# A change to a kernel

A Trainium2 kernel in Tile. Each change is traced through the code before it is run; then its result is given, and at the end why.

## The inputs

From the reference program:

~~~python
D_MODEL = 1024
BATCH = 1
SEQ = 2048
DEPTH = 1
DEC_BATCH = 1
DEC_SEQ = 64
PAST_LEN = 512
CHUNK = 64
D_MIX = D_MODEL
SSM_WIDTH = D_MIX // 2
SSM_GROUP = 16
SSM_GROUPS = SSM_WIDTH // SSM_GROUP
SSM_STATE = 64
SSM_BLOCK = 128
ATTN_WIDTH = D_MIX - SSM_WIDTH
HEAD_DIM = 64
N_HEADS = ATTN_WIDTH // HEAD_DIM
Q_BLOCK = 128
ATTN_SCALE = HEAD_DIM ** -0.5
NORM_EPS = 1e-6
IN_WIDTH = 2 * SSM_WIDTH + 4 * ATTN_WIDTH + N_HEADS
IN_SPLITS = [SSM_WIDTH, 2 * SSM_WIDTH, 2 * SSM_WIDTH + ATTN_WIDTH, 2 * SSM_WIDTH + 2 * ATTN_WIDTH,
             2 * SSM_WIDTH + 3 * ATTN_WIDTH, 2 * SSM_WIDTH + 4 * ATTN_WIDTH]
kernel_name = 'hymba_s5_fox_stream_step'
~~~

The reference program's inputs, by name, type and shape:

~~~text
x_prompt: float32 [1, 2048, 1024]
x_sample: float32 [1, 64, 1024]
cache_k: float32 [1, 1, 512, 8, 64]
cache_v: float32 [1, 1, 512, 8, 64]
cache_logf: float32 [1, 1, 512, 8]
state_ssm_re: float32 [1, 1, 32, 64]
state_ssm_im: float32 [1, 1, 32, 64]
c_prompt: float32 [1, 1024]
c_sample: float32 [1, 1024]
w_ada: float32 [1, 1024, 3072]
b_ada: float32 [1, 3072]
norm_g: float32 [1, 1024]
w_in: float32 [1, 1024, 3080]
b_f: float32 [1, 8]
q_norm_g: float32 [1, 64]
k_norm_g: float32 [1, 64]
ssm_log_dt: float32 [1, 32]
ssm_a_re: float32 [1, 32, 64]
ssm_a_im: float32 [1, 32, 64]
ssm_b_re: float32 [1, 32, 64, 16]
ssm_b_im: float32 [1, 32, 64, 16]
ssm_c_re: float32 [1, 32, 16, 64]
ssm_c_im: float32 [1, 32, 16, 64]
ssm_d: float32 [1, 32, 16]
w_glu: float32 [1, 512, 512]
b_glu: float32 [1, 512]
w_out: float32 [1, 1024, 1024]
~~~

## The kernel

This version passes the check below. Parts that the changes do not touch are left out, as marked.

~~~python
import math
from contextlib import ExitStack, contextmanager
from types import SimpleNamespace
import concourse.bass as bass
import concourse.tile as tile
from concourse import mybir
F32 = mybir.dt.float32
F32R = mybir.dt.float32r
BF16 = mybir.dt.bfloat16
AF = mybir.ActivationFunctionType
ALU = mybir.AluOpType
AX = mybir.AxisListType
PSUM = bass.MemoryType.PSUM
DRAM = bass.MemoryType.DRAM
P = 128
D = 1024
KT = D // P
SEQ = 2048
# ... lines 19 to 21 left out
G = 32
NS = 64
PG = 16
SW = 512
# ... lines 26 to 31 left out
TC = 8
NCH = SEQ // TC
NCS = DEC // TC
CW = NCH + NCS
# ... lines 36 to 46 left out
R_S5K = (150.5, 170.75)
R_S5W = (170.75, 182)
R_S5U = (182, 200)
R_GLU = (110.25, 172.25)
R_AUP = (172.25, 200)
R_ALO = (0, 110.25)
# ... lines 53 to 58 stand in the diff
        self.segs, self.used = [], []
        self.add(segs)
        self.bufs = bufs
        self.rings = {}
    def again(self, key, shape, dtype):
        size, i, slots, made = self.rings[key]
        at, n = slots[(i - 1) % len(slots)], math.prod(shape[1:]) * 4
        if (at, n, dtype) not in made:
            made[at, n, dtype] = self.nc.alloc_sbuf_tensor_at(
                "%s_%d_%d" % (key, at, len(made)), [P, math.prod(shape[1:])], dtype, offset=SBUF + at).ap()
        return shaped(made[at, n, dtype], shape, dtype)
    def add(self, segs):
        self.segs += [[int(1024 * a), int(1024 * b)] for a, b in segs]
    def join(self):
        old, self.segs = sorted(x for x in self.segs if x[1] > x[0]), []
        for a, b in old:
            if self.segs and self.segs[-1][1] == a:
                self.segs[-1][1] = b
            else:
                self.segs.append([a, b])
    def fill(self, first, last):
        self.segs = []
        at = int(1024 * first)
        for a, b in sorted(self.used) + [(int(1024 * last), 0)]:
            if a > at:
                self.segs.append([at, a])
            at = b
    def take(self, n):
        for s in self.segs:
            if s[1] - s[0] >= n:
                s[0] += n
                self.used.append((s[0] - n, s[0]))
                return s[0] - n
        raise ValueError("region too small for %d bytes: %s" % (n, self.segs))
    def room(self, n):
        return sum((s[1] - s[0]) // n for s in self.segs)
    def ring(self, tag, size, bufs):
        self.rings.setdefault(tag, [size, 0, [], {}])[2].extend(self.take(size) for _ in range(bufs))
    def tile(self, shape, dtype, name=None, tag=None, bufs=None):
        n = math.prod(shape[1:]) * (2 if dtype == BF16 else 4)
        key = tag or name
        if key not in self.rings:
            self.ring(key, -(-n // 32) * 32, bufs or self.bufs)
        size, i, slots, made = self.rings[key]
        self.rings[key][1] += 1
        assert n <= size
        at = slots[i % len(slots)]
        if (at, n, dtype) not in made:
            made[at, n, dtype] = self.nc.alloc_sbuf_tensor_at(
                "%s_%d_%d" % (key, at, len(made)), [P, math.prod(shape[1:])], dtype, offset=SBUF + at).ap()
        return shaped(made[at, n, dtype], shape, dtype)
    def at(self, key, at, shape, dtype):
        n = math.prod(shape[1:]) * 4
        made = self.rings.setdefault(("at", key), [0, 0, [], {}])[3]
        if (at, n, dtype) not in made:
            made[at, n, dtype] = self.nc.alloc_sbuf_tensor_at(
                "%s_%d_%d" % (key, at, len(made)), [P, math.prod(shape[1:])], dtype, offset=SBUF + at).ap()
        return shaped(made[at, n, dtype], shape, dtype)
# ... lines 117 to 130 left out
class Banks:
    def __init__(self, mem, *banks):
        self.banks = [mem[b] for b in banks]
    def tile(self, shape, dtype, name=None, tag=None):
        t = self.hold()
        self.free(t)
        return shaped(t[:, :math.prod(shape[1:])], shape, dtype)
    def hold(self):
        return self.banks.pop(0)
    def free(self, t):
        self.banks.append(t)
def shaped(t, shape, dtype):
    if t.dtype != dtype:
        t = t.bitcast(dtype)
    t = t[:shape[0]]
    if len(shape) > 2:
        names = ["d%d" % i for i in range(len(shape) - 1)]
        t = t.rearrange("p (%s) -> p %s" % (" ".join(names), " ".join(names)),
                        **{m: v for m, v in zip(names, shape[1:])})
    return t
def Step(tc, a, o, ctx):
    nc = tc.nc
    nosync = mybir.DependencyInfo(mybir.DependencyClass.NoSync, mybir.DependencyReason.DATA)
    S, PL = nc.scalar, nc.gpsimd
    V, PE = Chain(tc, nc.vector, nosync), Chain(tc, nc.tensor, nosync)
    def pool(name, bufs=1, space=None, es=ctx, **kw):
        if space is not None:
            kw["space"] = space
        return es.enter_context(tc.tile_pool(name=name, bufs=bufs, **kw))
    def bc(ap, shape):
        return ap.to_broadcast(shape)
    def padd(out, x, y, op=ALU.add):
        PL.tensor_tensor(out, x, y, op=op)
    def pmul(out, x, y):
        padd(out, x, y, ALU.mult)
# ... lines 166 to 180 left out
    dram = pool("dram", 1, DRAM)
    u_d = dram.tile([TC, SW, CW], F32, name="u_d")
    q_d = dram.tile([NT, SW], F32, name="q_d")
    z_d = dram.tile([D, TC, CW], F32, name="z_d")
    ys_d = dram.tile([TC, SW, CW], F32, name="ys_d")
    ma_d = dram.tile([SW, TC, CW], F32, name="ma_d")
    ms_d = dram.tile([SW, TC, CW], F32, name="ms_d")
    gt_d = dram.tile([2, D], F32, name="gt_d")
# ... lines 189 to 195 stand in the diff
    cst = Region(nc, R_CST)
    def banks(es, name, n, w=512):
        return [pool("%s%d" % (name, i), 1, PSUM, es).tile([P, w], F32, name="%s%d" % (name, i)) for i in range(n)]
    psum = banks(ctx, "bank", 2)
    ident = cst.tile([P, P], F32, name="ident")
    PL.memset(ident, 0.0)
    PL.affine_select(out=ident, in_=ident, compare_op=ALU.not_equal, fill=1.0, base=0,
                     pattern=[[-1, P]], channel_multiplier=1)
    identr = cst.tile([P, P], F32R, name="identr")
    V.tensor_copy(identr, ident)
# ... lines 206 to 211 left out
    sel = [cst.tile([P, P], BF16, name="sel%d" % i) for i in range(4)]
# ... lines 213 to 219 left out
    kg = cst.tile([P, HD], F32, name="kg")
    qg = cst.tile([P, HD], F32, name="qg")
    bfb = cst.tile([P, H], F32, name="bfb")
    def params():
        nc.sync.dma_start(bfb, a["b_f"][0].partition_broadcast(P))
        nc.sync.dma_start(kg, a["k_norm_g"][0].partition_broadcast(P))
# ... lines 226 to 232 stand in the diff
            for h in range(2):
                PL.affine_select(out=x[:, h], in_=x[:, h], compare_op=ALU.not_equal, fill=1.0,
                                 base=-64 * h - (0 if low else -64), pattern=[[-1, P]], channel_multiplier=1)
                if row is not None:
                    y = x[:, h, :64] if low else x[:, h, 64:]
                    PL.affine_select(out=y, in_=y, compare_op=ALU.not_equal, fill=0.0, base=-64 * h - row,
                                     pattern=[[0, 64]], channel_multiplier=1)
                    y = x[:, h, 64:] if low else x[:, h, :64]
                    PL.affine_select(out=y, in_=y, compare_op=ALU.not_equal, fill=1.0, base=-64 * h - row,
                                     pattern=[[0, 64]], channel_multiplier=1)
                V.tensor_copy(sel[i][64 * h:64 * h + 64], x[64 * h:64 * h + 64, h])
        for i, sign in enumerate((1, 1, -1, -1)):
            x = tmp.tile([P, 2, 64], F32, name="tri")
            V.memset(x, 0.0)
            for h in range(2):
                PL.affine_select(out=x[:, h], in_=x[:, h], compare_op=ALU.is_ge, fill=NEG, base=64 * h * sign,
                                 pattern=[[sign, 64]], channel_multiplier=-sign)
                if i in (0, 3):
                    PL.affine_select(out=x[:, h], in_=x[:, h], compare_op=ALU.not_equal, fill=NEG,
                                     base=-64 * h - (0 if i == 0 else 63), pattern=[[0, 64]], channel_multiplier=1)
                V.tensor_copy(tri[64 * h:64 * h + 64, i], x[64 * h:64 * h + 64, h])
# ... lines 254 to 257 left out
    mcol = cst.tile([P, 52], F32, name="mcol")
    gsc = cst.tile([P, KT, 2], F32, name="gsc")
    shf = cst.tile([P, KT, 2], F32, name="shf")
# ... lines 261 to 264 left out
    def split(x, hi, lo, eh=None, el=None, keep=False):
        eh = eh or S
        if eh is V:
            V.tensor_copy(hi, x)
        else:
            i = S.copy(hi, x)
            if keep:
                tc.keep_in_program_order(i)
        if el is V:
            V.tensor_tensor(lo, x, hi, op=ALU.subtract)
        else:
            padd(lo, x, hi, ALU.subtract)
    def rsq(out, ss, n):
        V.tensor_scalar(out, ss, 1.0 / n, EPS, op0=ALU.mult, op1=ALU.add)
        PL.tensor_tensor(out, out, bc(mhalf[:out.shape[0]], list(out.shape)), op=ALU.pow)
    def table(name, *funcs):
        seen = [i for i in nc.cur_bb.bb.instructions if isinstance(i, mybir.InstActivation) and i.func in funcs]
        load = S.preload_act_table_set(name)
        for i in seen:
            tc.add_manual_dep(load.ins, i.name, nosync)
        tables.append(load.ins)
# ... lines 286 to 299 left out
    def mm3(ps, ah, al, bh, bl, first, last):
        PE.matmul(ps, ah, bh, start=first, stop=False)
        PE.matmul(ps, ah, bl, start=False, stop=False)
        PE.matmul(ps, al, bh, start=False, stop=last)
    return SimpleNamespace(**locals())
class Ada:
    def __init__(self, e):
# ... lines 307 to 314 stand in the diff
        nc.sync.dma_start(rows[8:16], a["c_sample"].rearrange("o (k p) -> (o k) p", p=P))
        nc.sync.dma_start(rows[16:24], a["norm_g"].rearrange("o (k p) -> (o k) p", p=P))
        nc.sync.dma_start(rows[24:48], a["b_ada"].rearrange("o (k p) -> (o k) p", p=P))
        nc.sync.dma_start(rows[48:52], a["b_glu"].rearrange("o (k p) -> (o k) p", p=P))
        self.brow = sb.tile([2, D], F32, name="brow")
        nc.sync.dma_start(self.brow, a["b_ada"][0, 2 * D:3 * D].partition_broadcast(2))
        pt = self.ps.tile([P, 512], F32, name="pt")
        PE.transpose(pt[:, :P], rows, e.ident)
        V.tensor_copy(e.mcol, pt[:, :52])
        V.tensor_scalar(e.hbg, e.mcol[:, 48:52], 0.5, None, op0=ALU.mult)
        th = sb.tile([P, 16], F32, name="th")
        S.activation(th, e.mcol[:, 0:16], AF.Tanh, scale=0.5)
        sg = sb.tile([P, 16], F32, name="sg")
        V.tensor_scalar(sg, th, 0.5, 0.5, op0=ALU.mult, op1=ALU.add)
        self.cT = sb.tile([P, KT, 32], F32, name="cT")
# ... lines 330 to 372 stand in the diff
            V.tensor_tensor(gt, pt[:2], self.brow[:, cs], op=ALU.add)
# ... lines 374 to 384 stand in the diff
        self.ht = Region(e.nc)
        self.hs = ([0, 512], [36, 512]), ([16, 640], [52, 576])
        self.dec = Region(e.nc, (70, 72), bufs=1)
        self.wp = Region(e.nc, R_WP)
# ... lines 389 to 398 stand in the diff
        if g == 3:
            t.append((16, DEC, 1))
        return t
    def parts(self, g):
        return tuple(self.ht.at("h%d" % i, 1024 * at, [P, KT, w], F32R) for i, (at, w) in enumerate(self.hs[g % 2]))
    def load(self, g, i0):
        e = self.e
        xs = self.normed[g, i0] = []
        for i, r, s in self.tiles(g)[i0:i0 + 2]:
            x = self.xp.tile([P, D], F32, tag="x", name="x", bufs=4)
            e.nc.sync.dma_start(x[:r], e.rows(e.x_s if s else e.x_p, i))
            xs.append((x, r))
    def scale(self, g, i0, keep=False):
        e = self.e
        for x, r in self.normed[g, i0]:
# ... lines 414 to 416 left out
            if keep:
                e.tc.keep_in_program_order(q)
            e.rsq(ss[:r], ss[:r], D)
            e.V.tensor_scalar(x[:r], x[:r], ss[:r], None, op0=ALU.mult)
    def norm(self, g, steps=False):
        e = self.e
        nc, V, S, PL, PE = e.nc, e.V, e.S, e.PL, e.PE
        self.h[g] = hi, lo = self.parts(g)
        ts = self.tiles(g)
        for i0 in range(0, len(ts), 2):
            s = ts[i0][2]
            if not steps:
                if (g, i0) not in self.normed:
                    self.load(g, i0)
                self.scale(g, i0)
            xs = self.normed.pop((g, i0))
            c0 = P * i0
            w = sum(r for _, r in xs)
            for k in range(0, KT, 2):
                pt = self.pst.tile([P, 2, 256], F32, tag="tr", name="tr")
                for k2 in range(2):
                    c = 0
# ... lines 439 to 444 stand in the diff
                                 bias=e.shf[:, k + k2, s:s + 1])
                e.split(hf[:, :, :w], hi[:, k:k + 2, c0:c0 + w], lo[:, k:k + 2, c0:c0 + w], eh=V, el=V)
# ... lines 447 to 463 stand in the diff
            for c, n in cs:
                self.e.nc.sync.dma_start(st[:, :, off:off + n],
                                         self.e.w_in[P * k0:P * k0 + 512, c:c + n].rearrange("(k p) c -> p k c", p=P))
                off += n
            w.st.append(st)
        return w
    def part(self, w):
        k = len(w.hi)
        st = w.st[k // 4]
        h, l = (self.wp.tile([P, 2, 264], F32R, tag="w" + x, name="w" + x, bufs=5) for x in ("hi", "lo"))
        self.e.split(st[:, k % 4:k % 4 + 2, :w.n], h[:, :, :w.n], l[:, :, :w.n], el=self.e.V)
        w.hi += [h[:, 0], h[:, 1]]
        w.lo += [l[:, 0], l[:, 1]]
    PARTS = [("k", 1536, 0), ("k", 1792, 256), ("v", 2048, 0), ("v", 2304, 256), ("q", 1024, 0), ("q", 1280, 256),
             ("z", 512, 0), ("z", 768, 256), ("z", 2560, 512), ("z", 2816, 768)]
    def columns(self, kind, base):
        return [(base, 256)] + ([(3072, 8)] if (kind, base) == ("k", 1536) else [])
    def blocks(self, kind, row, gs, w):
        for g in gs:
            if kind in "uz":
                for c in range(2):
                    pieces = [(0, 512)] if kind == "z" else [(0, 256), (256, 256)]
                    for t0, n in [(0, 256), (256, 320)] if g == 3 else pieces:
                        yield n // 256, g, self.channels(kind, row + P * c, slice(c * P, c * P + P), g, t0, n, w)
            else:
                for i, tile in enumerate(self.tiles(g)):
                    yield 1, g, self.natural(kind, row, g, i, tile, w)
    def channels(self, kind, row, cs, g, t0, n, w):
        e = self.e
        hi, lo = self.h[g]
        t, m = 2 * g + t0 // NCH, n // NCH
        pm = self.ps.tile([P, 512], F32, tag="mm", name="mm")
        for k in range(KT):
            e.mm3(pm[:, :n], w.hi[k][:, cs], w.lo[k][:, cs], hi[:, k, t0:t0 + n], lo[:, k, t0:t0 + n], k == 0, k == KT - 1)
            if k % 2:
                yield
        if kind == "u" and n == 256:
            x = self.ev.tile([P, 256], F32, tag="ev", name="ue", bufs=4)
# ... lines 502 to 508 stand in the diff
                         pm[:, 256:n].rearrange("p (t c) -> p t c", t=TC))
                e.nc.sync.dma_start(e.u_d[:, row:row + P, NCH:].rearrange("t p c -> p t c"),
                                    x[:, 256:n].rearrange("p (t c) -> p t c", t=TC))
            return
        e.act(x[:, :n], pm[:, :n], AF.Tanh, scale=0.5)
        yield
        e.V.scalar_tensor_tensor(x[:, :n], x[:, :n], 1.0, pm[:, :n], op0=ALU.add, op1=ALU.mult)
        e.nc.sync.dma_start(e.z_d[row:row + P, t:t + m, :NCH], x[:, :m * NCH].rearrange("p (t c) -> p t c", t=m))
        if n == 320:
            e.nc.sync.dma_start(e.z_d[row:row + P, :, NCH:], x[:, 256:n].rearrange("p (t c) -> p t c", t=TC))
    def natural(self, kind, c0, g, i, tile, w):
        e = self.e
        V, S, PE = e.V, e.S, e.PE
        hi, lo = self.h[g]
        nr, r, s = tile
        n = w.n
        pm = self.ps.tile([P, 512], F32, tag="mm", name="mm")
        t = self.ev.tile([P, 256], F32, tag="ev", name="ev", bufs=4)
        cs = slice(i * P, i * P + r)
        for k in range(KT):
            if s == 0:
                e.mm3(pm[:r, :n], hi[:, k, cs], lo[:, k, cs], w.hi[k][:, :n], w.lo[k][:, :n], k == 0, k == KT - 1)
            else:
                for j, x in enumerate((w.hi[k], w.lo[k])):
                    PE.matmul(pm[:, :n], hi[:, k, 512:640], x[:, :n], start=k == j == 0, stop=k == KT - 1 and j == 1)
            if k % 2:
                yield
        if s:
            both = self.dec.tile([P, 264], F32, name="both")
            S.copy(both[:r, :n], pm[r:, :n])
            V.tensor_tensor(both[:r, :n], both[:r, :n], pm[:r, :n], op=ALU.add)
            pm = both
        S.copy(t[:r], pm[:r, :256])
        if n > 256:
            f = e.lf[:r, 16 if s else 8 * (nr % 2) + nr // 2]
            S.copy(f, pm[:r, 256:264])
            e.padd(f, f, e.bfb[:r])
        yield
        if kind != "v":
            tv = t[:r].rearrange("p (h d) -> p h d", d=HD)
            ss = self.ev.tile([P, 4], F32, tag="qss", name="qss", bufs=4)
            sq = self.dec.tile([P, HD], BF16, name="hsq")
            for h in range(4):
                S.activation(sq[:r], tv[:, h], AF.Square, accum_out=ss[:r, h:h + 1])
            e.rsq(ss[:r], ss[:r], HD)
            yield
            gw = e.qg if kind == "q" else e.kg
            V.tensor_tensor(tv, tv, e.bc(ss[:r].unsqueeze(2), [r, 4, HD]), op=ALU.mult)
# ... lines 557 to 568 stand in the diff
            bs = list(self.blocks(kind, row, gs, w))
# ... lines 570 to 576 stand in the diff
                turns = [[0, 0], [0, 1], [1, 1], [0, 1]] if first else [list(range(len(now)))] * (KT // 2)
                for k, turn in enumerate(turns):
                    for i in turn:
                        next(now[i][2])
                    share += each
                    if k < KT // 2 - 1:
                        share = self.aside(side, share)
                if at == 0 and more:
                    nw = self.fetch(*self.columns(*stretches[j + 1][:2]))
                at += len(now)
                with self.e.tc.high_priority():
                    for _, _, b in now:
                        next(b, None)
                    if nw and not nw.hi and max(2, len(bs) - 5) <= at <= len(bs) - 2:
                        self.part(nw)
                    if nw and at == len(bs):
                        while len(nw.hi) < KT:
                            self.part(nw)
                    for _, _, b in now if kind in "kq" else ():
                        next(b, None)
                if after and (at == len(bs) or bs[at][1] != g):
                    after(g)
                share = self.aside(side, share)
                with self.e.tc.high_priority():
                    for _, _, b in now:
                        for _ in b:
                            pass
            w = nw
    @staticmethod
    def aside(side, share):
        while share >= 1:
            share -= 1
            next(side, None)
        return share
    def began(self, g):
        self.forget = g
        if not g:
            self.ev.rings["th"][2].pop()
    def logs(self):
        e = self.e
        nc, V, S, sb, lf = e.nc, e.V, e.S, self.ev, e.lf
        e.table("natural_log_exp_and_others", AF.Tanh, AF.Gelu_apprx_tanh)
        ab = sb.tile([P, 17, H], F32, tag="lab", name="lab", bufs=1)
        e.act(ab, lf, AF.Abs)
        e.act(ab, ab, AF.Exp, scale=-1.0)
        e.act(ab, ab, AF.Ln, bias=1.0)
        e.table("gelu_apprx_tanh_and_others", AF.Exp, AF.Ln, AF.Abs)
        V.scalar_tensor_tensor(lf, lf, 0.0, ab, op0=ALU.min, op1=ALU.subtract)
        lf_p, lf_s = e.o["lf_p"][0, 0], e.o["lf_s"][0, 0]
        nc.sync.dma_start(lf_p.rearrange("(f p t) h -> p f (t h)", f=2, t=TC), lf[:, :16].rearrange("p (f t) h -> p f (t h)", f=2))
        nc.sync.dma_start(e.rows(lf_s, 16), lf[:DEC, 16])
        nc.sync.dma_start(lf[:, :16], lf_p.rearrange("(t p) h -> p t h", p=P))
        cl = self.cl = sb.tile([P, 5, H], F32, tag="cl", name="cl", bufs=1)
# ... lines 630 to 632 left out
    def logf(self, ps):
        e = self.e
        V, PE, sb = e.V, e.PE, self.ev
# ... lines 636 to 641 left out
            pt = ps.tile([P, 512], F32, name="pt")
# ... lines 643 to 652 left out
class S5:
# ... lines 654 to 659 left out
        self.ps = self.pst = Banks(e.psum, 5, 6, 7, 0, 4)
        self.us = {}
    def setup(self):
        e = self.e
        nc, V, S, PL, PE, a = e.nc, e.V, e.S, e.PL, e.PE, e.a
        cp = self.cp
        sb = Region(e.nc, (R_S5K[0], R_S5U[1]))
        def tl(name, shape, p=sb):
# ... lines 668 to 696 left out
        pt = self.pst.tile([P, 512], F32, tag="tr", name="tr")
# ... lines 698 to 706 left out
        def ts(out, x, s1, s2=None, op0=ALU.mult, op1=ALU.add):
# ... lines 708 to 716 left out
        e.act(self.r8, lam, AF.Exp, scale=float(TC))
# ... lines 718 to 721 left out
        ts(kk, kk, 12582912.0, op0=ALU.add)
# ... lines 723 to 747 left out
        hs = tl("hs", [G])
        e.act(hs, ang, AF.Sin, scale=0.5)
        e.table("gelu_apprx_tanh_and_others", AF.Sin)
        yield
        cs = tl("cs", [G])
# ... lines 753 to 856 left out
    def consts(self, s):
        e = self.e
        nc, V, S, PL, PE = e.nc, e.V, e.S, e.PL, e.PE
# ... lines 860 to 866 left out
        tc, ts = (p.tile(sh, F32, tag="tmp", name="tmp", bufs=1) for p in (wk, self.up))
# ... lines 868 to 873 left out
        V.tensor_tensor(tc, ai, bi, op=ALU.mult)
        V.tensor_tensor(cv, ar, br, op=ALU.mult)
# ... lines 876 to 885 left out
        V.tensor_tensor(cv, cv, tc, op=ALU.subtract)
        btt = wk.tile([P, GS, TC, PG], F32, tag="btt", name="btt", bufs=1)
        add = lin(btt, self.b1, self.pre[:, gs, 0:TC], self.b2, self.pim[:, gs, 0:TC], [P, GS, TC, PG], ALU.add)
# ... lines 889 to 898 left out
        pt = self.pst.tile([P, 512], F32, tag="tr", name="tr")
# ... lines 900 to 904 left out
        pt = self.pst.tile([P, 512], F32, tag="tr", name="tr")
# ... lines 906 to 927 left out
    def load(self, s):
        us = self.us[s] = self.up.tile([P, GS, CW], F32, name="us", bufs=3)
        for g in range(GS):
            self.e.nc.sync.dma_start(us[:, g], self.group(self.e.u_d, GS * s + g))
    def run(self, s):
        e = self.e
        nc, V, S, PL, PE = e.nc, e.V, e.S, e.PL, e.PE
# ... lines 935 to 942 left out
        ps = []
# ... lines 944 to 984 left out
        V.tensor_tensor(aa, aa, bb, op=ALU.add)
# ... lines 986 to 988 left out
        nc, V, S, PL, PE = e.nc, e.V, e.S, e.PL, e.PE
# ... lines 990 to 1002 left out
        for _ in range(5):
# ... lines 1004 to 1029 left out
        nc, V, S, PL, PE = e.nc, e.V, e.S, e.PL, e.PE
# ... lines 1031 to 1035 left out
        pt = self.pst.tile([P, 512], F32, tag="tr", name="tr")
# ... lines 1037 to 1043 left out
class Attn:
# ... lines 1045 to 1065 left out
        self.kv, self.values, self.q, self.ready = {}, {}, {}, {}
# ... lines 1067 to 1076 left out
    def bias(self, ps):
        e = self.e
        nc, V, S, PE = e.nc, e.V, e.S, e.PE
        tmp = Region(e.nc, R_GLU)
# ... lines 1081 to 1086 left out
        pt = ps.tile([P, 512], F32, tag="tr", name="tr")
# ... lines 1088 to 1095 left out
        for h in range(2):
            V.tensor_copy(cx[:, :, 64 * h], e.bc(one[:, 0:1], [P, 21]))
            c = e.cm.rearrange("p (a b) t -> p t a b", b=2)[:, :, :, h]
            hi, lo = (cx[:, :, 64 * h + 1:64 * h + 9].rearrange("p t (a b) -> p t a b", b=2)[:, :, :, i] for i in range(2))
# ... lines 1100 to 1109 left out
        for hp, ms in enumerate(self.mq):
# ... lines 1111 to 1122 left out
    def claim(self, shape, tag, last, dtype=F32R):
# ... lines 1124 to 1135 left out
    def load(self):
        e = self.e
        nc = e.nc
        if not self.todo or len(self.loaded) == 4:
            return
        what, hp, kind = self.todo[0]
        if what == "k":
            new = kind == "n"
            if not self.can("kw" if new else "ks", 2):
                return
            nt, rows = (1, DEC) if new else (4, P)
            w = nt * rows
            t0 = 20 if new else 16 if kind == "c" else 4 * kind
            last = self.last(hp, kind)
            c = slice(hp * P, hp * P + P)
            kn = self.mem.tile([P, 4, P], F32, tag="kn", name="kn")
            if new:
                nc.sync.dma_start(kn[:rows, 0], e.k_s[:, c])
            else:
                kd, r0 = (e.ck, 0) if kind == "c" else (e.k_p, 512 * kind)
                nc.sync.dma_start(kn, kd[r0:r0 + 512, c].rearrange("(t p) c -> p t c", p=P))
            hi, lo = (self.claim([P, w], "kw" if new else "ks", last) for _ in range(2))
            self.kv[hp, kind] = hi, lo, self.kb[:, t0 * P:], nt, rows, kind
        else:
            if not self.can("qs", 2):
                return
            i = hp
            hp, qt = self.order[i]
            nt, rows = (4, P) if qt < 4 else (1, P)
            c = slice(hp * P, hp * P + P)
            kn = self.mem.tile([P, 4, P], F32, tag="kn", name="kn")
            if qt < 4:
                nc.sync.dma_start(kn, e.q_d[512 * qt:512 * qt + 512, c].rearrange("(t p) c -> p t c", p=P))
            else:
                nc.sync.dma_start(kn[:64, 0], e.q_d[SEQ:NT, c])
                nc.sync.dma_start(kn[64:128, 0], e.q_d[SEQ:NT, c])
            hi, lo = (self.claim([P, 512], "qs", i) for _ in range(2))
            self.q[i] = hi, lo
        self.loaded.append((self.unit, self.todo.pop(0), kn, nt, rows, hi, lo))
# ... lines 1175 to 1180 left out
        for kind in self.kinds(qt):
# ... lines 1182 to 1200 left out
        ps = self.twin()
# ... lines 1202 to 1213 left out
    def turned(self, late, to=None):
        e = self.e
        if self.smq and (late or self.smq[0][0] < self.unit) and self.can("sm", 1):
            _, i, nt = self.smq.pop(0)
# ... lines 1218 to 1226 left out
        _, (what, i, _), x, nt, rows, hi, lo = self.loaded.pop(0)
        pt = self.f.tile([P, 512], F32, tag="tr", name="tr") if to is None else to
# ... lines 1229 to 1237 left out
    def biases(self):
        e = self.e
        while len(self.bias_at) < len(self.jobs):
# ... lines 1241 to 1248 left out
            t0 = 20 if new else 16 if kind == "c" else 4 * kind
# ... lines 1250 to 1258 left out
    def maxima(self):
        e = self.e
        V = e.V
# ... lines 1262 to 1274 left out
        if t == pi == 0:
            self.pm = self.mem.tile([P, 4, 2, 4], F32, tag="pm", name="pm")
        qh = self.q[i][0]
        kh, kl, kb, kt, rows, kind = self.kv[hp, kinds[pi]]
        cb = self.bias_at[self.job]
        ts = slice(t * P, t * P + P)
        n = (t + 1) * P if kind == qt else (kt - 1) * P + rows
        ps = self.twin()
# ... lines 1283 to 1304 left out
        for j, (dst, lhs, rhs) in enumerate(ops):
# ... lines 1306 to 1338 left out
    def scores(self, tile, kd, t):
        e = self.e
        V, PL = e.V, e.PL
        kh, kl, kb, kt, rows, kind = self.kv[tile.hp, kd]
# ... lines 1343 to 1348 left out
        ps = self.twin()
        ops = []
        for a, b in ((kh, qh), (kl, qh), (kh, ql), (kb, sm)):
            for h in range(2):
                hs = slice(64 * h, 64 * h + 64)
# ... lines 1354 to 1377 left out
    def decoded(self, tile):
# ... lines 1379 to 1381 left out
        for kd in ("c", "n"):
            kh, kl, kb, kt, rows, kind = self.kv[tile.hp, kd]
            ps = self.twin()
            for t in range(kt):
                kc = slice(t * P, t * P + rows)
                ops = []
                for a, b in ((kh, qh), (kl, qh), (kh, ql), (kb, sm)):
                    for h in range(2):
                        hs = slice(64 * h, 64 * h + 64)
# ... lines 1391 to 1424 left out
        pt = self.f.tile([P, 512], F32, tag="tr", name="sum") if tile.qt < 4 else e.psum[0][:, P:2 * P]
# ... lines 1426 to 1449 left out
    def run(self, out):
# ... lines 1451 to 1457 left out
        self.st = 1
        e.V.strict = True
# ... lines 1460 to 1468 left out
        for at, unit in enumerate(units):
# ... lines 1470 to 1500 left out
            i, blocks, first, last = unit[0]
# ... lines 1502 to 1571 left out
        for _ in range(16):
# ... lines 1573 to 1579 left out
        e.V.strict = False
        return weights
class Glu:
# ... lines 1583 to 1585 left out
        self.steps = 2 * TC
        self.y, self.yt, self.z = {}, {}, {}
    def start(self):
# ... lines 1589 to 1591 left out
        st = []
        for k in range(0, 4, 2):
            st.append(self.wk.tile([P, 2, SW], F32, tag="wgs", name="wgs"))
# ... lines 1595 to 1597 left out
        for _ in range(3):
# ... lines 1599 to 1608 left out
    def load(self, b):
        if b < self.steps:
            t, j = divmod(b, 2)
            y = self.y[b] = self.wk.tile([P, 2, CW], F32, name="yt", bufs=6)
            self.e.nc.sync.dma_start(y, self.e.ys_d[t, 256 * j:256 * j + 256].rearrange("(k p) c -> p k c", p=P))
# ... lines 1614 to 1618 left out
    def part(self, b):
        if b < self.steps:
            hl = self.yt[b] = [self.wk.tile([P, 2, CW], F32R, name="y" + i, bufs=4) for i in "hl"]
            self.e.split(self.y[b], *hl)
    def mm(self, b):
# ... lines 1624 to 1630 left out
        for c in range(2):
            pg = self.ps.tile([P, CW], F32)
            cs = slice((2 * j + c) * P, (2 * j + c + 1) * P)
# ... lines 1634 to 1639 left out
        e.V.tensor_tensor(x, x, self.z[b], op=ALU.mult)
        e.nc.sync.dma_start(e.ms_d[256 * j:256 * j + 256, t].rearrange("(k p) c -> p k c", p=P), x)
class Out:
# ... lines 1643 to 1648 left out
        self.b, self.a, self.x, self.acc, self.tmp, self.gate = {}, {}, {}, {}, {}, {}
# ... lines 1650 to 1660 left out
    def operands(self, i):
# ... lines 1662 to 1666 left out
        e.tc.keep_in_program_order(e.V.tensor_tensor(b22, b22, b12, op=ALU.subtract))
        e.padd(b12, b12, b11, ALU.subtract)
        e.V.tensor_tensor(t2, b22, b11, op=ALU.add)
        e.padd(b21, b21, t2, ALU.subtract)
        for t, x in (("t3", b22), ("t1", b12), ("t2", t2), ("t4", b21)):
            hi = self.pre.tile([P, 256], F32R, name="ph", bufs=4)
# ... lines 1673 to 1675 left out
    def fetch(self, t, k, to=None):
        self.b[t, k] = to or tuple(self.mem.tile([P, 512], F32R, name="%s%s%d" % (x, t, k)) for x in "hl")
        for i in range(2):
            self.e.nc.sync.dma_start(self.b[t, k][i].bitcast(F32), self.e.t_d[t][k, i])
    def weights(self):
# ... lines 1681 to 1689 left out
        def part():
            st, key = late.pop(0)
            h, l = (mem.tile([P, 512], F32R, name="o%s%s%d" % ((x,) + key)) for x in "hl")
            e.tc.keep_in_program_order(e.S.copy(h, st))
            low = lambda: e.V.tensor_tensor(l, st, h, op=ALU.subtract)
            low() if self.idle() else self.lows.append(low)
            self.b[key] = h, l
        for k in range(4):
            for i, j in blocks:
# ... lines 1699 to 1709 left out
                st = mem.tile([P, 512], F32, name="ost")
# ... lines 1711 to 1769 left out
    def load(self, p, *js):
        for j in js or (0, 1):
            m = self.mem.tile([P, 4, 2 * P], F32, tag="m%d" % j, name="m%d" % j)
            self.e.nc.sync.dma_start(m, (self.e.ms_d, self.e.ma_d)[j][:, p, :NCH].rearrange("(k p) c -> p k c", p=P))
            self.a.update({(p, "a%d%d" % (i + 1, j + 1)): m[:, :, P * i:P * i + P] for i in range(2)})
# ... lines 1775 to 1786 left out
    def split(self, p, *names, keep=False):
        for name in names:
            hi, lo = (self.mem.tile([P, 4, P], F32R, tag="m" + x + name, name="m" + x) for x in "hl")
            self.e.split(self.a[p, name], hi, lo, el=self.e.V, keep=keep)
            self.a[p, name] = hi, lo
    def multiply(self, acc, a, b, first=True):
        ah, al = a
        for k in range(4):
            bh, bl = self.b[b, k]
            for q, (lhs, rhs) in enumerate(((ah, bh), (ah, bl), (al, bh))):
                self.e.PE.matmul(acc, lhs[:, k], rhs, start=first and k == q == 0, stop=k == 3 and q == 2,
                                 skip_group_check=True)
    def temp(self):
        return self.mem.tile([P, 512], F32, tag="ot", name="ot")
    def product(self, p, n):
        e = self.e
        S, V = e.S, e.V
        bank, a, b = self.PRODUCTS[n]
        first = n in (1, 5, 6)
# ... lines 1806 to 1854 left out
        for i, (lhs, rhs) in enumerate(ops):
# ... lines 1856 to 1869 left out
    def run(self, weights):
# ... lines 1871 to 1878 left out
        for _ in weights:
            pass
        self.load(2)
# ... lines 1882 to 1884 left out
        self.fetch("t3", 3, [self.mem.at("late", x, [P, 512], F32R) for x in self.mem.rings["ost"][2][:2]])
        for i, n in ((0, 1), (1, 1), (0, 0), (1, 0)):
            self.plain(i, n, 0)
        for k in range(4):
            self.fetch("t4", k, self.b["b12", k])
# ... lines 1890 to 1902 left out
        for p in range(1, 8):
# ... lines 1904 to 1922 left out
            if q:
                self.split(q, "s3", "a12")
                if q < 7:
                    self.load(q + 1)
            else:
                x = self.x[15][:, :512]
                e.V.tensor_tensor(self.tmp[p, 1], self.tmp[p, 1], self.gate[0, 0], op=ALU.mult)
                e.padd(x, x, self.tmp[p, 1])
            self.product(p, 3)
            self.product(p, 4)
def body(tc, a, o):
    with ExitStack() as top:
        e = Step(tc, a, o, top)
        low = top.enter_context(ExitStack())
        fixed = e.psum
        e.psum = e.banks(low, "low", 6) + fixed
        ip = InProj(e)
        s5 = S5(e)
# ... lines 1941 to 1977 stand in the diff
            ip.scale(3, 0, True)
            yield
            yield
            ip.scale(3, 2, True)
            yield
            for n, _ in enumerate(ip.norm(3, True)):
                if n == 3:
                    ip.load(3, 4)
                    for x in gates:
                        next(x)
                if n == 6:
                    ip.scale(3, 4, True)
# ... lines 1990 to 1993 left out
            for x in gates:
                for _ in x:
# ... lines 1996 to 1998 left out
            next(s5_setup)
            yield
        def rest():
            yield from second()
            ip.ev.rings["th"][2].append(int(1024 * R_TH))
            yield from s5_setup
            c = 0
            for n, _ in enumerate(s5.sets()):
                if n % 10 == 5 and ip.forget == 1:
                    ip.forget = n
                    ip.logs()
# ... lines 2010 to 2020 left out
            yield from ip.logf(s5.ps)
            made.append(Attn(e))
            yield
            yield from made[0].bias(s5.ps)
            made.append(Glu(e))
# ... lines 2026 to 2032 stand in the diff
                after = (lambda g: ip.get(g - 2)) if half[0] and i == 9 else None
                if not half[0] and not i:
                    after = ip.began
                ts.append((kind, base, row, half, {"v": 2, "z": 1.5}.get(kind, 1), after))
        ip.line(ts, side, w)
        n = 0
        for _ in side:
            n += 1
        if n:
            print("steps behind the projection:", n)
        at, glu = made
        low.close()
        e.psum = fixed
        with ExitStack() as es:
            at.twins = e.banks(es, "twin", 2, 1024)
            with ExitStack() as es2:
                glu.ps = Banks(e.banks(es2, "glu", 2), 0, 1)
                at.glu(glu)
            e.table("natural_log_exp_and_others", AF.Tanh, AF.Gelu_apprx_tanh)
            at.twins += e.banks(es, "twin", 1, 1024)
            weights = at.run(out)
        e.PE.strict = False
        out.ps = Banks(e.banks(top, "last", 6) + e.psum, *range(8))
# ... lines 2056 to 2063 left out
def kernel(**inputs):
# ... lines 2065 to 2069 left out
    for name in _INS:
        x = _np.ascontiguousarray(inputs[name])
        arrays[f"in_{name}_dram"] = x
        a[name] = nc.dram_tensor(f"in_{name}_dram", x.shape, mybir.dt.from_np(x.dtype), kind="ExternalInput").ap()
    for i, (name, shape) in enumerate(_OUTS):
        o[name] = nc.dram_tensor(f"out_{i}_dram", shape, F32, kind="ExternalOutput").ap()
# ... lines 2076 to 2079 left out
~~~

## The check

Each version is built for the chip and then run in the instruction-level simulator with its race detector on. The run must end, and the outputs must be finite and agree with the reference within bounds. A version can fail by a data race, a semaphore race, a deadlock, NaN or inf, wrong values, a read of memory that it has not written, or a refusal by the build. The simulator fills memory that was never written with NaN and refuses most reads of bytes that still belong to an earlier tile. Tile gives a tile its slot at its first write; tiles of one tag take their slots in the order in which the code first writes them, while other ready work may be reordered; a deadlock over slots is found when the kernel is built.

## Change 1, to the kernel above

~~~diff
--- before.py
+++ after.py
@@ -53,6 +53,8 @@
 R_PRE = (137, 150.5)
 R_CST = (200, 207.75)
 R_TH = 130.75
+R_HF = ((182.5, 194.5), (126.5, 130.5), (150.5, 166.5))
+R_MASK = (194.5, 196)
 class Region:
     def __init__(self, nc, *segs, bufs=1):
         self.nc = nc
@@ -189,7 +191,7 @@
     kd_d = dram.tile([NSET, 32 * GS * (2 * TC - 1), PG], F32, name="kd_d")
     cb_d = dram.tile([H, 21 * P], F32, name="cb_d")
     t_d = {t: dram.tile([4, 2, P, 512], F32, name=t) for t in ("t1", "t2", "t3", "t4")}
-    h_d = [[dram.tile([P, KT, 512], F32, name="h%d%d" % (g, i)) for i in range(2)] for g in range(2)]
+    h_d = [dram.tile([P, 2, KT, 256], F32, name="h%d" % g) for g in range(2)]
     def rows(ap, i):
         v = ap.rearrange("(c t) w -> t c w", t=TC)
         return v[i // 2, P * (i % 2):P * (i % 2) + P] if i < 16 else v
@@ -226,7 +228,7 @@
         nc.sync.dma_start(qg, a["q_norm_g"][0].partition_broadcast(P))
         V.tensor_scalar(qg, qg, HD ** -0.5, None, op0=ALU.mult)
     def masks():
-        tmp = Region(nc, R_S5W)
+        tmp = Region(nc, R_MASK)
         for i, (low, row) in enumerate(((True, 0), (False, None), (True, None), (False, 63))):
             x = tmp.tile([P, 2, P], F32, name="sel")
             V.memset(x, 0.0)
@@ -307,8 +309,9 @@
         nc, V, S, PL, PE, a = e.nc, e.V, e.S, e.PL, e.PE, e.a
         self.e = e
         self.sb = sb = Region(e.nc, R_S5C)
-        self.wp = Region(e.nc, (R_S5K[0], R_S5U[1] - 4), (18, 36), (54, 72), bufs=4)
-        self.ps = Banks(e.psum, 5, 6, 7)
+        self.scales = Region(e.nc, (18, 36), (54, 72), bufs=2)
+        self.wp = Region(e.nc, (R_S5K[0], R_S5U[1] - 4), bufs=2)
+        self.ps = Banks(e.psum, 6, 7)
         rows = sb.tile([P, P], F32, name="rows")
         V.memset(rows, 0.0)
         nc.sync.dma_start(rows[0:8], a["c_prompt"].rearrange("o (k p) -> (o k) p", p=P))
@@ -330,43 +333,32 @@
         V.memset(self.cT, 0.0)
         for s in range(2):
             V.tensor_tensor(self.cT[:, :, s], e.mcol[:, 8 * s:8 * s + 8], sg[:, 8 * s:8 * s + 8], op=ALU.mult)
-        self.mt = sb.tile([P, 24, 2], F32, name="mt")
+        self.sT = sb.tile([P, KT, 32], F32, name="sT")
+        V.memset(self.sT, 0.0)
         self.sel = sb.tile([P, 32], F32, name="sel")
         V.memset(self.sel, 0.0)
         for j in range(4):
             PL.affine_select(out=self.sel, in_=self.sel, compare_op=ALU.not_equal, fill=1.0, base=-32 * j,
                              pattern=[[-1, 32]], channel_multiplier=1)
-    def chunk(self, n):
-        for _ in self.steps(n):
-            pass
     def steps(self, n):
         e = self.e
         nc, V, S, PL, PE = e.nc, e.V, e.S, e.PL, e.PE
-        mt = self.mt
-        w = self.wp.tile([P, KT, 512], F32, name="wada")
+        w = (self.scales if n in (2, 3) else self.wp).tile([P, KT, 512], F32, name="wada")
         for k2 in range(2):
             x = nc.sync.dma_start(w[:, 4 * k2:4 * k2 + 4], e.w_ada[512 * k2:512 * k2 + 512, n * 512:n * 512 + 512]
                                   .rearrange("(k p) c -> p k c", p=P))
             if n > 3:
                 e.tc.keep_in_program_order(x)
         yield
-        pm = self.ps.tile([P, 512], F32, name="pm")
-        for r in range(2):
-            for j in range(4):
-                PE.matmul(pm[32 * j:32 * j + 32], self.cT[:, 4 * r + j], w[:, 4 * r + j],
-                          start=(r == 0), stop=(r == 1), skip_group_check=True)
-        ms = self.sb.tile([P, 512], F32, name="ms", bufs=2)
-        S.copy(ms, pm)
+        ms = self.fold(self.cT, lambda k: w[:, k])
         if n > 3:
             yield
+        pt = self.ps.tile([P, 512], F32, name="pt")
         if n < 4:
-            pt = self.ps.tile([P, 512], F32, name="pt")
             for i in range(4):
-                PE.transpose(pt[:, i * P:i * P + P], ms[:, i * P:i * P + P], e.ident)
-            V.tensor_reduce(mt[:, 4 * n:4 * n + 4], pt.rearrange("p (i j s) -> p i s j", i=4, s=32)[:, :, 0:2, :],
-                            axis=AX.X, op=ALU.add)
+                PE.matmul(pt[:, 2 * i:2 * i + 2], ms[:, i * P:i * P + P], self.sel[:, :2], start=True, stop=True)
+            mt = pt[:, :8].rearrange("p (i s) -> p i s", s=2)
         else:
-            pt = self.ps.tile([P, 512], F32, name="pt")
             PE.matmul(pt[:32], self.sel, ms, start=True, stop=True)
             gt = self.sb.tile([2, 512], F32, name="gt", bufs=2)
             cs = slice((n - 4) * 512, (n - 3) * 512)
@@ -374,11 +366,31 @@
             nc.sync.dma_start(e.gt_d[:, cs], gt)
         k = slice(4 * (n % 2), 4 * (n % 2) + 4)
         if n in (0, 1):
-            V.tensor_tensor(e.shf[:, k], mt[:, 4 * n:4 * n + 4], e.bc(e.mcol[:, 24:32][:, k].unsqueeze(2), [P, 4, 2]), op=ALU.add)
+            V.tensor_tensor(e.shf[:, k], mt, e.bc(e.mcol[:, 24:32][:, k].unsqueeze(2), [P, 4, 2]), op=ALU.add)
+            V.tensor_copy(self.sT[:, k, 0:1], e.shf[:, k, 0:1])
         if n in (2, 3):
-            V.tensor_tensor(e.gsc[:, k], mt[:, 4 * n:4 * n + 4], e.bc(e.mcol[:, 32:40][:, k].unsqueeze(2), [P, 4, 2]), op=ALU.add)
+            V.tensor_tensor(e.gsc[:, k], mt, e.bc(e.mcol[:, 32:40][:, k].unsqueeze(2), [P, 4, 2]), op=ALU.add)
             V.scalar_tensor_tensor(e.gsc[:, k], e.gsc[:, k], 1.0, e.bc(e.mcol[:, 16:24][:, k].unsqueeze(2), [P, 4, 2]),
                                    op0=ALU.add, op1=ALU.mult)
+    def fold(self, lhs, rhs):
+        e = self.e
+        n = rhs(0).shape[1]
+        pm = self.ps.tile([P, 512], F32, name="pm")
+        for r in range(2):
+            for j in range(4):
+                e.PE.matmul(pm[32 * j:32 * j + 32, :n], lhs[:, 4 * r + j], rhs(4 * r + j),
+                            start=(r == 0), stop=(r == 1), skip_group_check=True)
+        ms = self.sb.tile([P, 512], F32, name="ms", bufs=2)
+        e.S.copy(ms[:, :n], pm[:, :n])
+        return ms
+    def shifted(self, w):
+        e = self.e
+        ms = self.fold(self.sT, lambda k: w.st[k // 4][:, k % 4, :256])
+        pt = self.ps.tile([P, 512], F32, name="pt")
+        for c in range(2):
+            e.PE.matmul(pt[:, 2 * c:2 * c + 2], ms[:, c * P:c * P + P], self.sel[:, :2], start=True, stop=True)
+        w.bias = self.sb.tile([P, 4], F32, name="ub", bufs=2)
+        e.V.tensor_copy(w.bias, pt[:, :4])
 class InProj:
     def __init__(self, e):
         self.e = e
@@ -389,10 +401,11 @@
         self.xp = Region(e.nc, R_X, (R_S5U[1] - 4, R_S5U[1]))
         self.ev = Region(e.nc, R_EV, bufs=2)
         self.ev.ring("th", 2048, 2)
-        self.wlo = e.V
+        self.hf = Region(e.nc, *R_HF, bufs=16)
         self.ps = Banks(e.psum, 1, 2, 3)
         self.h = {}
         self.normed = {}
+        self.puts = []
         self.forget = -1
     def tiles(self, g):
         t = [(4 * g + i, P, 0) for i in range(4)]
@@ -439,6 +452,10 @@
                     for x, r in xs:
                         PE.transpose(pt[:, k2, c:c + r], x[:r, (k + k2) * P:(k + k2) * P + P], e.ident[:r, :r])
                         c += r
+                if g < 2:
+                    self.scaled(g, i0, k, pt)
+                    yield
+                    continue
                 hf = self.xp.tile([P, 2, 256], F32, tag="hf", name="hf", bufs=2)
                 for k2 in range(2):
                     S.activation(hf[:, k2, :w], pt[:, k2, :w], AF.Identity, scale=e.gsc[:, k + k2, s:s + 1],
@@ -447,17 +464,32 @@
                 if s:
                     V.tensor_copy(hi[:, k:k + 2, c0 + w:c0 + 2 * w], lo[:, k:k + 2, c0:c0 + w])
                 yield
-    def put(self, g):
-        for x, d in zip(self.h[g], self.e.h_d[g]):
-            for k in range(0, KT, 4):
-                yield self.e.nc.sync.dma_start(d[:, k:k + 4], x.bitcast(F32)[:, k:k + 4, :512])
+    def scaled(self, g, i0, k, pt):
+        e = self.e
+        ks, cs = slice(k, k + 2), slice(P * i0, P * i0 + 256)
+        hi, lo = (x[:, ks, cs] for x in self.h[g])
+        for k2 in range(2):
+            e.S.activation(hi[:, k2], pt[:, k2], AF.Identity, scale=e.gsc[:, k + k2, 0:1])
+            e.V.scalar_tensor_tensor(lo[:, k2], pt[:, k2], e.gsc[:, k + k2, 0:1], hi[:, k2], op0=ALU.mult,
+                                     op1=ALU.subtract)
+        hf = self.hf.tile([P, 2, 256], F32, name="hs")
+        e.padd(hf, hi, lo)
+        self.puts.append((e.h_d[g][:, i0 // 2, ks], hf))
+    def put(self, n):
+        for _ in range(n):
+            self.e.nc.sync.dma_start(*self.puts.pop(0))
     def get(self, g):
-        self.h[g] = self.parts(g)
+        e = self.e
+        hi, lo = self.h[g] = self.parts(g)
         for k in range(0, KT, 4):
-            for x, d in zip(self.h[g], self.e.h_d[g]):
-                self.e.nc.sync.dma_start(x.bitcast(F32)[:, k:k + 4, :512], d[:, k:k + 4])
+            for i in range(2):
+                e.nc.sync.dma_start(lo.bitcast(F32)[:, k:k + 4, 256 * i:256 * i + 256], e.h_d[g][:, i, k:k + 4])
+        for k in range(KT):
+            h, x, b = hi[:, k, :512], lo[:, k, :512], e.shf[:, k, 0:1]
+            e.S.activation(h, x.bitcast(F32), AF.Identity, bias=b)
+            e.V.scalar_tensor_tensor(x, x.bitcast(F32), b, h, op0=ALU.add, op1=ALU.subtract)
     def fetch(self, *cs):
-        w = SimpleNamespace(st=[], hi=[], lo=[], n=sum(n for _, n in cs))
+        w = SimpleNamespace(st=[], hi=[], lo=[], n=sum(n for _, n in cs), bias=None)
         for k0 in range(0, KT, 4):
             st = self.wp.tile([P, 4, 264], F32, tag="wst", name="wst", bufs=2)
             off = 0
@@ -502,7 +534,7 @@
         else:
             x = self.ev.tile([P, 512], F32, tag="th", name="th")
         if kind == "u":
-            e.S.copy(x[:, :256], pm[:, :256])
+            self.plus(x[:, :256], pm[:, :256], w.bias[:, cs.start // 64:cs.start // 64 + 1] if g < 2 else None)
             e.nc.sync.dma_start(e.u_d[TC - 1 - t, row:row + P, :NCH], x[:, :256])
             if n > 256:
                 e.S.copy(x[:, 256:n].rearrange("p (t c) -> p t c", t=TC)[:, ::-1],
@@ -557,12 +589,34 @@
             V.tensor_tensor(tv, tv, gw[:r].unsqueeze(1).to_broadcast([r, 4, HD]), op=ALU.mult)
         out = {"q": (e.q_d[:SEQ], e.q_d[SEQ:]), "k": (e.k_p, e.k_s), "v": (e.v_p, e.v_s)}[kind][s]
         e.nc.sync.dma_start(e.rows(out[:, c0:c0 + 256], nr), t[:r])
-    def line(self, stretches, side, ready=None):
-        w = ready
-        if not w:
-            w = self.fetch(*self.columns(*stretches[0][:2]))
-            for _ in range(4):
-                self.part(w)
+    def plus(self, out, x, bias):
+        if bias is None:
+            self.e.S.copy(out, x)
+        else:
+            self.e.S.activation(out, x, AF.Identity, bias=bias)
+    def first(self, w, banks, ad, cols):
+        e = self.e
+        nw = self.fetch(cols)
+        for n, (g, t0) in enumerate((g, t0) for g in range(2) for t0 in (0, 256)):
+            hi, lo = self.h[g]
+            ts = slice(t0, t0 + 256)
+            at = [0, 0]
+            for c in [0, 1] * 4 if n else [0, 0, 1, 1] * 2:
+                for k in range(at[c], at[c] + 2):
+                    cs = slice(P * c, P * c + P)
+                    e.mm3(e.psum[banks[2 * g + c]][:, ts], w.hi[k][:, cs], w.lo[k][:, cs], hi[:, k, ts], lo[:, k, ts],
+                          k == 0, k == KT - 1)
+                at[c] += 2
+            with e.tc.high_priority():
+                for c in range(2):
+                    x = self.ev.tile([P, 256], F32, tag="ev", name="ue", bufs=4)
+                    self.plus(x, e.psum[banks[2 * g + c]][:, ts], w.bias[:, 2 * c:2 * c + 1])
+                    e.nc.sync.dma_start(e.u_d[TC - 1 - 2 * g - t0 // 256, P * c:P * c + P, :NCH], x)
+                for _ in range((0, 0, 2, 2)[n]):
+                    self.part(nw)
+        ad.shifted(nw)
+        return nw
+    def line(self, stretches, side, w):
         share = 0
         for j, (kind, base, row, gs, rate, after) in enumerate(stretches):
             nw = None
@@ -570,7 +624,7 @@
             at = 0
             more = j + 1 < len(stretches)
             while at < len(bs):
-                first = j and not at and kind != "z"
+                first = not at and kind != "z"
                 now = bs[at:at + (2 if first or more and at == len(bs) - 2 else 1)]
                 g = now[-1][1]
                 each = sum(size for size, _, _ in now) * (rate[g] if isinstance(rate, dict) else rate) / (KT // 2)
@@ -1941,37 +1995,41 @@
         ip.pst = Banks(e.psum, 0, 4)
         ip.load(0, 0)
         ad = Ada(e)
+        e.masks()
+        chunks = {n: ad.steps(n) for n in (2, 3, 0, 1)}
+        next(chunks[2])
+        next(chunks[3])
         w = ip.fetch((0, 256))
+        ip.load(0, 2)
+        next(chunks[0])
+        for n in (2, 3):
+            next(chunks[n], None)
         for _ in range(4):
             ip.part(w)
-        for n in (0, 2, 1, 3):
-            ad.chunk(n)
         e.params()
-        for g in range(2):
-            for _ in ip.norm(g):
-                pass
-            if not g:
-                for _ in ip.put(g):
-                    pass
-        e.masks()
+        for n, _ in enumerate(ip.norm(0)):
+            if n == 3:
+                ip.load(1, 0)
+        ip.load(1, 2)
+        next(chunks[1])
+        for n, _ in enumerate(ip.norm(1)):
+            if n == 3:
+                next(chunks[0], None)
+        next(chunks[1], None)
+        ad.shifted(w)
         out = Out(e)
         s5_setup = s5.setup()
         made = []
         def second():
             ip.load(2, 0)
             ip.load(2, 2)
-            put = ip.put(1)
             yield
             for i0 in (0, 2):
                 ip.scale(2, i0, True)
-                e.tc.keep_in_program_order(next(put))
                 yield
             gates = [ad.steps(n) for n in (4, 5)]
-            e.tc.keep_in_program_order(next(put))
             yield
             for n, _ in enumerate(ip.norm(2, True)):
-                if n == 1:
-                    e.tc.keep_in_program_order(next(put))
                 if n % 4 == 3:
                     ip.load(3, n // 4 * 2)
                 yield
@@ -2026,7 +2084,9 @@
             yield from made[1].start()
         side = rest()
         e.PE.strict = True
-        ts = [("u", 0, 0, (0, 1), 0, None), ("u", 256, 256, (0, 1, 2), {0: 1, 1: 2, 2: 2}, None),
+        w = ip.first(w, (1, 2, 3, 5), ad, (256, 256))
+        ip.put(16)
+        ts = [("u", 256, 256, (0, 1, 2), {0: 1, 1: 2, 2: 2}, None),
               ("u", 0, 0, (2, 3), {2: 2.5, 3: 4}, None), ("u", 256, 256, (3,), 4, None)]
         for half in ((2, 3), (0, 1)):
             for i, (kind, base, row) in enumerate(ip.PARTS):
~~~

### Trace

1. The diff, in order.
- Constants: `R_HF` (12 + 4 + 16 KiB) and `R_MASK` (1.5 KiB).
- `h_d`: two DRAM tiles `[P, 2, KT, 256]` replace four `[P, KT, 512]`.
- `masks` takes its scratch from `R_MASK`.
- `Ada`: `scales` at (18, 36), (54, 72) and `wp` from 150.5 to 196, two buffers each; banks 6 and 7; `mt` goes, `sT` comes; new `fold` and `shifted`.
- `InProj`: region `hf` with ring "hs" of 16, list `puts`, new `scaled`, `put` and `get`, `w.bias`, `plus`, `first`, and `line` now takes `w`.
- `body`: the chunks run as interleaved generators; `put` leaves `second`; `first` handles u columns 0 to 255 and prefetches 256 to 511.

2. Mask scratch. Tag "sel" is `[P, 2, P]` F32, 1024 bytes; "tri" is `[P, 2, 64]`, 512 bytes. With bufs=1 the sum is 1536 bytes, and 194.5 to 196 holds 1536. The printed tiles fit exactly. Lines 254 to 257 are left out and are not judged.

3. Size of ring "hs". `hf` is `[P, 2, 256]` F32, 2048 bytes. `take` fills segments in order: 182.5 to 194.5 gives slots 0 to 5, 126.5 to 130.5 gives slots 6 and 7, 150.5 to 166.5 gives slots 8 to 15. That is 16 slots for 2 groups × 2 values of i0 × 4 values of k = 16 tiles, so no slot is reused before `ip.put(16)`. The ring does not overwrite itself.

4. DRAM round trip. `scaled` queues `e.h_d[g][:, i0 // 2, ks]`, shape [P, 2, 256], from an equal tile. `get` reads `h_d[g][:, i, k:k + 4]` into `lo[:, k:k+4, 256*i:...]`. Index i is i0 // 2, so the columns match. Then hi = x + b is rounded, and lo = (x + b) − hi is written in place after hi reads x. The ScalarE read precedes the VectorE overwrite in program order. The layout and arithmetic close.

5. Bias for u. g 0 and 1 hold scaled h without shift, and shift @ W is added through `w.bias`. `shifted` puts channel half c in columns 2c and 2c+1, one per sample. `first` reads `w.bias[:, 2 * c:2 * c + 1]`; `channels` reads `cs.start // 64`, which is 0 for c=0 and 2 for c=1. Both pick column s=0. `sT` is nonzero only in column 0, as prompts need. The staging `w.st` survives until `shifted(w)`, because the next `fetch` is inside `first`. Groups 2 and 3 still get the shift in `norm`. All of it rests on `e.shf` being right.

6. PSUM. `first` uses banks 1, 2, 3, 5; `Ada` 6 and 7; `pst` 0 and 4. Bank 1 takes columns 0 to 255, finishes all eight k, then columns 256 to 511 start with `start=True`. The Trainium skill's page on PSUM says that such a start clears bits, not data, over the bank; the earlier half has already stopped, so no sum is lost. The `fold` matmuls go to four separate quadrants, each with its own start. PSUM operands go only to ScalarE and VectorE; `padd` in `scaled` reads SBUF hi and lo, legal for GpSimd. These places close.

7. Chunk weights. A `wada` tile is `[P, 8, 512]` F32, 16 KiB, 2 KiB per k. `scales` gives 18 to 34 and 54 to 70. `next(chunks[2])` and `next(chunks[3])` load them, and the loop `for n in (2, 3): next(chunks[n], None)` consumes them before `norm(1)` writes the odd group's hi at 16 and lo at 52. Here the reader precedes the later writer.

8. Same question for `wp`. Its only segment begins at `R_S5K[0]` = 150.5. The first `wada` from it is chunk 0's, by `next(chunks[0])`: slot 0, 150.5 to 166.5. Chunk 1 gets 166.5 to 182.5. Slots 8 to 15 of "hs" also occupy 150.5 to 166.5. Is chunk 0's weight read before the first of them is written?

9. By hand. `norm(0)` has four tiles, i0 in (0, 2), k in (0, 2, 4, 6): eight calls of `scaled`, ring counts 0 to 7, none in the shared range. Then `next(chunks[1])` only starts a load. `norm(1)`, n=0: `scaled(1, 0, 0, pt)` takes count 8, at 150.5 to 152.5, and `e.padd(hf, hi, lo)` writes it. n=1 writes 152.5 to 154.5, n=2 writes 154.5 to 156.5, n=3 writes 156.5 to 158.5. Only after this fourth yield does the body run `if n == 3: next(chunks[0], None)`.

10. That resumption runs `self.fold(self.cT, lambda k: w[:, k])`. It reads w[:, 0] at 150.5, w[:, 1] at 152.5, w[:, 2] at 154.5, w[:, 3] at 156.5. Could an earlier resumption have consumed w? Chunk 0 had one `next` before, which stopped at the yield behind the DMAs, and the loop over (2, 3) leaves it out. So k = 0 to 3 of w_ada's first 512 columns are replaced by scaled activations of group 1; k = 4 to 7 at 158.5 to 166.5 are still intact.

11. How does it show? Both tensors sit at fixed addresses, and aliases such as `scales` under the parts of h already need ordering by address. With that ordering the sequence is DMA into w, `padd` over it, matmul reading it: ordered, but the content is wrong. The bytes have been written and are finite. The product gives finite wrong `e.shf[:, 0:4]`, for both samples, since `mt` carries two columns.

12. Reach. `shf` columns 0 to 3 shift channels 0 to 511 of h in every group, through `sT`, `get` and the `bias=e.shf` of groups 2 and 3. The replaced half of the contraction sums 512 activations against silu(c), unrelated to the weight values. Chunk 1 at 166.5 overlaps no "hs" slot and stays right.

13. Weighing. The overwrite follows from the traced program order on every schedule that keeps dependencies, and damages nearly all outputs. A race report would need the aliased accesses to be left unordered, which is less likely. No printed line shows a refusal of space or of an operand. The forecast is finite outputs that miss the reference.

Verdict before the run: it gives wrong values (chance of passing: 6 in 100).

### Result

The version read memory that it had not written, or went out of bounds.

~~~text
RuntimeError: Attempt to read data for sbuf tensor wada_154112_0_299 (id: 44) accessed memory that's potentially conflicting with
  - hs_154112_8_482 (line 109, 
~~~

## Trying a fix

Steps 9 and 10: `wada_154112_0_299` is chunk 0's weight (154112 = 150.5 × 1024), `hs_154112_8_482` slot 8; the message is cut there. Chunk 0 must finish before `norm(1)`. Same slip: in `first`, n=2's second `part(nw)` refills slot 0 of five, which n=3 still reads.

~~~diff
--- before.py
+++ after.py
@@ -613,5 +613,5 @@
                     self.plus(x, e.psum[banks[2 * g + c]][:, ts], w.bias[:, 2 * c:2 * c + 1])
                     e.nc.sync.dma_start(e.u_d[TC - 1 - 2 * g - t0 // 256, P * c:P * c + P, :NCH], x)
-                for _ in range((0, 0, 2, 2)[n]):
+                for _ in range((0, 0, 1, 3)[n]):
                     self.part(nw)
         ad.shifted(nw)
@@ -2013,7 +2013,7 @@
         ip.load(1, 2)
         next(chunks[1])
-        for n, _ in enumerate(ip.norm(1)):
-            if n == 3:
-                next(chunks[0], None)
+        next(chunks[0], None)
+        for _ in ip.norm(1):
+            pass
         next(chunks[1], None)
         ad.shifted(w)
~~~

Chunk 0's weight is now read after ring counts 0 to 7, which lie elsewhere, and before count 8 at 150.5. In `first`, one part takes the spare fifth slot, and the other three follow the last matmuls on `w`. No tile or space is added. The remaining risk is the neighbours of 126.5 to 130.5 and of `R_S5C`, whose bounds are not printed, and some later fault that the stop hid. Chance of passing: 77 in 100.

The patched version passed the check.

The run confirms the two moves together; neither was tried alone, so the second fault rests on the slot count. The patched version was not run on a chip. The patch cures: chunk 0's weights are read before their bytes are reused, and `w` is read out before its slots are refilled. It gives up chunk 0's place between steps of `norm(1)` and prepares one part of `nw` later.

## Why change 1 failed

The check refuses most reads through one tensor of bytes that another tensor's tile has since taken over, the read by a matmul here among them, whatever finite values they hold. Before the change, `ad.chunk(n)` ran each chunk to its end ahead of either `norm`, so no suspended reader was left.

For the ring the rule is another: a slot that is filled again holds the new part under the same tensor, so the code must fill it after the last read of the old part. Before the change, `line` made one part ahead and the others only at `at == len(bs)`.

By the code, a chip following the failing order would multiply activations as weights and get wrong shifts; left unordered, the accesses would race. Either way it is harmed (not run).

The trace in hindsight. Steps 8 to 10 reached the cause. Step 11 failed: "The bytes have been written and are finite" judged by content. Assumed unchecked was that an overwritten alias can still be read. `alloc_sbuf_tensor_at` makes `wada` and `hs` separate tensors, so the refusal applies here. Step 13 inherits the error.

No step visited `for _ in range((0, 0, 2, 2)[n]):`. `part` uses rings of `bufs=5`, and `w` holds slots 0 to 3. After n=2 the first part of `nw` takes slot 4 and the second slot 0, over `w.hi[0]`, `w.hi[1]` and their low halves, which the matmuls of n=3 still read. This second fault would give wrong values (likely, not run alone), since the ring reuses one tensor per slot.

To carry over. When a staging ring is laid over a buffer whose reader is a suspended generator, find the first slot that overlaps and the resumption that reads; where the overlap has another tensor name, this checker refuses most such reads, a matmul's among them, before any value is compared. Count ring slots again where parts of the next operand are made while the current one is still in use.
